# A change to a kernel

A Trainium2 kernel in Tile. Each change is traced through the code before it is run; then its result is given, and at the end why.

## The inputs

From the reference program:

~~~python
D_MODEL = 2048
BATCH = 1
SEQ = 512
DEPTH = 1
DEC_BATCH = 8
DEC_SEQ = 4
PAST_LEN = 4096
PAGE_SIZE = 128
D_MIX = D_MODEL
N_MIXERS = 4
D_GROUP = D_MIX // N_MIXERS
N_SUB = 4
D_SUB = D_GROUP // N_SUB
D_IN = 8 * D_GROUP
CHUNK = 128
CONV_B_WIDTH = 31
POOL_WINDOWS = (2, 4, 8, 16)
POOL_PREV = max(POOL_WINDOWS) - 1
SCONV_WIDTH = 3
FFN_CONV_WIDTH = 3
D_FF = ((8 * D_MODEL // 3 + 127) // 128) * 128
N_MEM = 256
N_XHEADS = 4
D_XHEAD = 128
D_X = N_XHEADS * D_XHEAD
EPS = 1e-6
kernel_name = "hybrid_parallel_group_decoder_step"
_drawn_inputs = setup_inputs
def setup_inputs(seed: int = 0) -> dict:
    key = jax.random.key(seed)
    ks = iter(jax.random.split(key, 48))
    def nrm(shape, scale=1.0):
        return jax.random.normal(next(ks), shape, jnp.float32) * scale
    def gain(shape):
        return 1.0 + nrm(shape, 0.02)
    L = DEPTH
    return {
        'x_prompt': nrm((BATCH, SEQ, D_MODEL)),
        'x_sample': nrm((DEC_BATCH, DEC_SEQ, D_MODEL)),
        'cache_mem_k': nrm((L, DEC_BATCH, N_MEM, D_X)),
        'cache_mem_v': nrm((L, DEC_BATCH, N_MEM, D_X)),
        'state_conv_b': nrm((L, DEC_BATCH, CONV_B_WIDTH - 1, D_GROUP), 0.5),
        'state_pool': nrm((L, DEC_BATCH, POOL_PREV, D_GROUP)),
        'state_sconv': nrm((L, DEC_BATCH, SCONV_WIDTH - 1, D_GROUP), 0.5),
        'state_ffn_conv': nrm((L, DEC_BATCH, FFN_CONV_WIDTH - 1, 2 * D_FF)),
        'mem_prompt': nrm((BATCH, N_MEM, D_MODEL)),
        'g_mix_pre': gain((L, D_MODEL)),
        'g_mix_post': gain((L, D_MODEL)),
        'g_mem': gain((L, D_MODEL)),
        'g_x_pre': gain((L, D_MODEL)),
        'g_x_post': gain((L, D_MODEL)),
        'g_ffn_pre': gain((L, D_MODEL)),
        'g_ffn_post': gain((L, D_MODEL)),
        'w_in': nrm((L, D_MODEL, D_IN), D_MODEL ** -0.5),
        'w_out': nrm((L, D_MIX, D_MODEL), D_MIX ** -0.5),
        'a_norm_g': gain((L, D_GROUP)),
        'a_ws': nrm((L, N_SUB, CHUNK, CHUNK), CHUNK ** -0.5),
        'a_bs': 1.0 + nrm((L, N_SUB, CHUNK), 0.01),
        'b_conv_w': nrm((L, CONV_B_WIDTH, D_GROUP), CONV_B_WIDTH ** -0.5),
        'b_conv_b': nrm((L, D_GROUP), 0.02),
        'b_gn_g': gain((L, D_GROUP)),
        'b_gn_b': nrm((L, D_GROUP), 0.02),
        'c_lin': nrm((L, N_SUB, D_SUB, D_SUB), D_SUB ** -0.5),
        'c_scale': gain((L, D_GROUP)),
        'd_conv_w': nrm((L, SCONV_WIDTH, D_GROUP), SCONV_WIDTH ** -0.5),
        'w_xq': nrm((L, D_MODEL, D_X), D_MODEL ** -0.5),
        'w_xk': nrm((L, D_MODEL, D_X), D_MODEL ** -0.5),
        'w_xv': nrm((L, D_MODEL, D_X), D_MODEL ** -0.5),
        'w_xo': nrm((L, D_X, D_MODEL), D_X ** -0.5),
        'w_up': nrm((L, D_MODEL, 2 * D_FF), D_MODEL ** -0.5),
        'f_conv_w': nrm((L, FFN_CONV_WIDTH, 2 * D_FF), FFN_CONV_WIDTH ** -0.5),
        'w_down': nrm((L, D_FF, D_MODEL), D_FF ** -0.5),
    }
def setup_inputs(seed=0):
    import zlib
    import numpy as np
    out = dict(_drawn_inputs(seed))
    spreads = {}
    factors = {'g_mix_post': 3.621,
     'g_mem': 2.911,
     'g_x_pre': 4.641,
     'g_x_post': 12.811,
     'g_ffn_pre': 7.688,
     'g_ffn_post': 21.689,
     'a_norm_g': 9.049,
     'a_bs': 8.0,
     'b_conv_b': 5.071,
     'b_gn_g': 8.0,
     'b_gn_b': 8.0,
     'c_scale': 7.467}
    for name, (base, spread) in spreads.items():
        noise = np.random.default_rng([zlib.crc32(name.encode()), seed]).standard_normal(out[name].shape)
        drawn = base * np.exp(spread * noise) if base else spread * noise
        out[name] = __import__('jax').numpy.asarray(drawn.astype(out[name].dtype))
    for name, factor in factors.items():
        out[name] = (out[name] * factor).astype(out[name].dtype)
    return out
~~~

## The kernel

This version passes the check below. Parts that the changes do not touch are left out, as marked.

~~~python
from contextlib import ExitStack
import numpy as np
import concourse.bass as bass
import concourse.tile as tile
from concourse import bacc, mybir
from concourse._compat import with_exitstack
from concourse.bass_utils import run_bass_kernel_spmd
F32 = mybir.dt.float32
F32R = mybir.dt.float32r
AF = mybir.ActivationFunctionType
ALU = mybir.AluOpType
AX = mybir.AxisListType
P = 128
NP = 512
NS = 32
NT = NP + NS
HA = 256
DM = 2048
KD = DM // P
NG = 4
W31 = 31
WINS = (2, 4, 8, 16)
DFF = 5504
NF = DFF // P
LAST = ((0, 288), (288, NT))
FB = 8
BLOCKS = (8, 8, 8, 8, 7, 4)
NMEM = 256
EPS = 1e-6
RAW, WHL = 4, 8
NH = NT // 2
WARM = 6
NFORM = 7
QS = 128 ** -0.5
G_MIX_PRE, G_MIX_POST, G_MEM, G_X_PRE, G_X_POST, G_FFN_PRE, G_FFN_POST = range(7)
CV_BW, CV_BB, CV_GG, CV_GB, CV_AG, CV_CS, CV_DW = 0, 124, 128, 132, 136, 140, 144
@with_exitstack
def trunk_kernel(ctx: ExitStack, tc: tile.TileContext, I, O):
    nc = tc.nc
    dma = nc.sync.dma_start
    const = ctx.enter_context(tc.tile_pool(name="const", bufs=1))
    movp = ctx.enter_context(tc.tile_pool(name="movp", bufs=1))
    wp = ctx.enter_context(tc.tile_pool(name="wp", bufs=1))
    psm = ctx.enter_context(tc.tile_pool(name="psm", bufs=3, space=bass.MemoryType.PSUM))
    dram = ctx.enter_context(tc.tile_pool(name="dram", bufs=1, space=bass.MemoryType.DRAM))
    psa = ctx.enter_context(tc.tile_pool(name="psa", bufs=2, space=bass.MemoryType.PSUM))
    ffp = ctx.enter_context(tc.tile_pool(name="ffp", bufs=1))
    trunk = ctx.enter_context(ExitStack())
    resp = [trunk.enter_context(tc.tile_pool(name="resp", bufs=1))]
    def mov(name, dt=F32):
        return movp.tile([P, NT], dt, tag="mov", bufs=32, name=name)
    def res(name, dt=F32):
        return resp[0].tile([P, NT], dt, tag="res", bufs=16, name=name)
    def tmp(name):
        return movp.tile([P, 562], F32, tag="tmp", bufs=7, name=name)
    def mm_ps(name):
        return psm.tile([P, 1024], F32, tag="mm", name=name)
    def aux_ps(name):
        return psa.tile([P, 512], F32, tag="aux", name=name)
    def flat(ps):
        return ps[:, HA:HA + NT]
    def split(hi, lo, src, scale=None):
        if scale is None:
            nc.scalar.activation(hi, src, AF.Copy)
            nc.vector.tensor_tensor(lo, src, hi.bitcast(F32), op=ALU.subtract)
        else:
            nc.scalar.activation(hi, src, AF.Copy, scale=scale)
            nc.vector.scalar_tensor_tensor(lo, src, scale, hi.bitcast(F32), op0=ALU.mult, op1=ALU.subtract)
    def pair_tiles(name):
        return tuple(wp.tile([P, 1024], F32R, tag=f"w{x}", bufs=WHL // 2, name=f"{name}{x}") for x in "hl")
    class Weights:
        def __init__(self, ahead=WHL - 1):
            self.specs, self.held, self.made, self.used, self.ahead = [], {}, 0, 0, ahead
            self.open = None
        def add(self, src, kind="split", n=512, fresh=False):
            self.specs.append((src, kind, n, fresh))
        def pair(self, fresh):
            if self.open is None or fresh:
                self.open = pair_tiles(f"w{self.made}")
                return tuple(t[:, :512] for t in self.open)
            w, self.open = tuple(t[:, 512:] for t in self.open), None
            return w
        def fill(self, upto):
            while self.made < min(upto, len(self.specs)):
                src, kind, n, fresh = self.specs[self.made]
                if kind == "tmp":
                    raw = tmp(f"rawt{self.made}")[:, :512]
                else:
                    raw = wp.tile([P, 512], F32, tag="raw", bufs=RAW, name=f"raw{self.made}")
                dma(raw[:, :n], src)
                w = raw
                if kind == "split":
                    w = self.pair(fresh)
                elif kind == "mov":
                    w = (mov(f"wh{self.made}", F32R), mov(f"wl{self.made}", F32R))
                if kind in ("split", "mov"):
                    split(w[0][:, :n], w[1][:, :n], raw[:, :n])
                self.held[self.made] = w
                self.made += 1
        def next(self):
            self.fill(self.used + 1 + self.ahead)
            self.used += 1
            return self.held.pop(self.used - 1)
    W = Weights()
    C = Weights(RAW - 1)
    background = []
    def pause(cost):
        return cost, lambda: None
    credit = [0.0]
    def spend(budget):
        credit[0] += budget
        while background and credit[0] > 0:
            cost, f = background.pop(0)
            f()
            credit[0] -= cost
        if not background or budget > 1e6:
            credit[0] = 0.0
    HALVES = ((0, HA, 256, 512), (HA, NT, 512, 800))
    def mm6(ps, w, x, start, stop, k=0, halves=HALVES):
        wh, wl = (t[:, k * P:(k + 1) * P] for t in w)
        xh, xl = x
        for q, (a_, b_) in enumerate(((wh, xh), (wh, xl), (wl, xh))):
            for a, b, pa, pb in halves:
                nc.tensor.matmul(ps[:, pa:pb], lhsT=a_, rhs=b_[:, a:b], start=start and q == 0, stop=stop and q == 2)
    def add_project(src, ms, group, order=range(4)):
        for grp in ([ms[:group]] if group > 1 else []) + [[m] for m in (ms[group:] if group > 1 else ms)]:
            for kc in order:
                for m in grp:
                    W.add(src(m, kc))
    def project(ms, getx, evac, group, order=(0, 1, 2, 3), budget=1.2, ahead=0, at_step=None):
        seq = [kc * 4 + kk for kc in order for kk in range(4)]
        at_step = at_step or {}
        for gi, grp in enumerate(([ms[:group]] if group > 1 else []) + [[m] for m in (ms[group:] if group > 1 else ms)]):
# ... lines 134 to 158 left out
    gains = const.tile([P, 7, KD], F32, name="gains")
    dma(gains, I["gains"])
    warm = const.tile([P, 1], F32, name="warm")
    nc.gpsimd.memset(warm, 0.0)
    nc.scalar.activation(warm, warm, AF.Sigmoid)
    ident = const.tile([P, P], F32, name="ident")
    onesd = const.tile([P, P], F32, name="onesd")
    nc.gpsimd.memset(onesd, 1.0 / DM)
    mhalf = const.tile([P, 8], F32, name="mhalf")
    nc.gpsimd.memset(mhalf, -0.5)
    ss = const.tile([P, NT], F32, name="ss")
    rb = const.tile([P, NT], F32, name="rb")
    rb2 = const.tile([P, NT], F32, name="rb2")
    ss2 = rb2
    def gain(which, k):
        return gains[:, which, k:k + 1]
    def rstd_tokens(srcs, name, mean=onesd):
        n = srcs[0].shape[1]
        at = [min(a, n - P) for a in range(0, n, P)]
        pt = aux_ps(f"pt_{name}")
        r = const.tile([P, 5], F32, tag="rt", bufs=3, name=f"r_{name}")
# ... lines 180 to 187 left out
    def broadcast_tokens(r, dst, name):
        n = dst.shape[1]
        for a in range(0, n, 512):
            pb = aux_ps(f"pb_{name}_{a}")
            b = min(n, a + 512)
            for c in range(a, b, P):
                w = min(P, n - c)
                nc.tensor.matmul(pb[:, c - a:c - a + w], lhsT=r[:, c // P:c // P + 1].broadcast_to((P, P)),
                                 rhs=ident[:, P - w:], start=True, stop=True)
            nc.vector.tensor_copy(dst[:, a:b], pb[:, :b - a])
    def rstd(srcs, dst, name, mean=onesd):
        r = []
        return (lambda: r.append(rstd_tokens(srcs, name, mean))), (lambda: broadcast_tokens(r[0], dst, name))
    def add_square(src, dst, first, name, eng=None):
        if first:
            nc.scalar.activation(dst, src, AF.Square)
        else:
            n = src.shape[1]
            sq = tmp(f"sq_{name}")
            nc.scalar.activation(sq[:, :n], src, AF.Square)
            (eng or nc.vector).tensor_tensor(dst, dst, sq[:, :n], op=ALU.add)
    bms = [8, 12, 9, 13, 10, 14, 11, 15]
    dms = [m for i in range(NG) for m in (20 + i, 28 + i, 24 + i)]
    yorder = (3, 0, 2, 1)
    blocks = [list(range(sum(BLOCKS[:i]), sum(BLOCKS[:i + 1]))) for i in range(len(BLOCKS))]
    win, wout, wxk, wxq = (lambda m, kc, n=n: I[n][m, kc] for n in ("w_in", "w_out", "w_xk", "w_xq"))
    wup = lambda m, kc: I["w_up"][m, kc // 2][:, kc % 2 * 512:(kc % 2 + 1) * 512]
    add_project(win, bms, 3)
    add_project(win, [4, 5, 6, 7, *dms, 0, 1, 2, 3, 16, 17, 18, 19], 1)
    add_project(wout, list(range(KD)), 3, yorder)
    add_project(wxk, list(range(NG)), 1)
    for k in range(KD):
        W.add(I["w_xv"][k])
    add_project(wxq, list(range(NG)), 3)
    for j in range(8):
        for a2 in range(2):
# ... lines 224 to 229 left out
    for m in range(KD):
        W.add(I["w_xo"][m])
    warm_up = [m for i in range(WARM) for m in (i, NF + i)]
    add_project(wup, warm_up[:-3], 3)
    add_project(wup, warm_up[-3:], 3)
    def add_down():
        for bi, blk in enumerate(blocks):
            if blk is blocks[-1]:
                for m in range(KD):
                    W.add(I["w_down"][9, m], "split" if m < WHL else "mov", fresh=m == 0)
            else:
                for ms in [range(3)] + [[m] for m in range(3, KD)]:
                    for kc in range(2):
                        for m in ms:
                            if len(blk) == FB or kc == 0:
                                W.add(I["w_down"][bi * 2 + kc, m])
                            else:
                                W.add(I["w_down_3"][m], n=3 * P)
    xs = [None] * KD
    xraw = [None] * KD
    def square_x(k):
        add_square(xraw[k], ss, k == 0, f"x{k}")
    def get_x(k):
        if xs[k] is None:
            xr = xraw[k] = res(f"x{k}")
            dma(xr, I["xT"][k])
            xs[k] = (mov(f"xh{k}", F32R), mov(f"xl{k}", F32R))
            split(*xs[k], xr, gain(G_MIX_PRE, k))
            if k > 3:
                square_x(k)
            if k == KD - 1:
                dma(ident, I["ident"])
        return xs[k]
    ys = [None] * KD
    mems = [None] * KD
    with tc.tile_pool(name="ph1", bufs=1) as ph:
        cv = ph.tile([P, 156], F32, name="cv")
        onesm = ph.tile([P, P], F32, name="onesm")
        nc.gpsimd.memset(onesm, 1.0 / P)
        def col(off, i):
            return cv[:, off + i:off + i + 1]
        def smp(t):
            return t[:, NP:NT].rearrange("p (b t) -> p b t", b=8)
        def ext_tile(name, hist, state, i):
            n = NP + hist
            if hist == 30:
                e = ph.tile([P, 814], F32, tag="extb", bufs=4, name=name)
            else:
                e = ph.tile([P, 680], F32, tag="ext", bufs=2, name=name)
            nc.gpsimd.memset(e[:, 0:hist], 0.0)
            es = e[:, n:n + 8 * (hist + 4)].rearrange("p (b t) -> p b t", b=8)
            dma(es, state[i])
            return e, es
        hold = {}
        exts = {}
        def early_b(m, ps):
            hold[m] = tmp(f"b{m}")[:, :NT]
            nc.scalar.activation(hold[m], flat(ps), AF.Copy)
# ... lines 288 to 303 left out
        def mixer_b(i):
# ... lines 305 to 308 left out
            def tap(t):
                w = col(CV_BW, i * W31 + t)
                if t == W31 - 1:
                    nc.vector.tensor_scalar(acc[:, :NP], e[:, t:t + NP], w, col(CV_BB, i), op0=ALU.mult, op1=ALU.add)
                    nc.vector.tensor_scalar(accs, es[:, :, t:t + 4], w, col(CV_BB, i), op0=ALU.mult, op1=ALU.add)
                else:
                    nc.vector.scalar_tensor_tensor(acc[:, :NP], e[:, t:t + NP], w, acc[:, :NP],
                                                   op0=ALU.mult, op1=ALU.add)
                    nc.vector.scalar_tensor_tensor(accs, es[:, :, t:t + 4], w, accs, op0=ALU.mult, op1=ALU.add)
            def center():
                for a_, b_ in ((0, NP), (NP, NT)):
                    mp = aux_ps(f"bmean{i}_{a_}")
                    nc.tensor.matmul(mp[:, :b_ - a_], lhsT=onesm, rhs=acc[:, a_:b_], start=True, stop=True)
                    nc.vector.tensor_tensor(acc[:, a_:b_], acc[:, a_:b_], mp[:, :b_ - a_], op=ALU.subtract)
                got["sq"] = tmp(f"bsq{i}")[:, :NT]
                nc.scalar.activation(got["sq"], acc, AF.Square)
            def norm():
                got["r"] = rstd_tokens([got["sq"]], f"gn{i}", onesm)
            def norm2():
                broadcast_tokens(got["r"], got["sq"], f"gn{i}")
            def scaled():
                nc.vector.tensor_tensor(acc, acc, got["sq"], op=ALU.mult)
                got["sg"] = tmp(f"bsg{i}")[:, :NT]
                nc.scalar.activation(got["sg"], acc, AF.Sigmoid, scale=col(CV_GG, i), bias=col(CV_GB, i))
                nc.scalar.activation(acc, acc, AF.Identity, scale=col(CV_GG, i), bias=col(CV_GB, i))
            def gate():
                nc.vector.tensor_tensor(acc, acc, got["sg"], op=ALU.mult)
# ... lines 336 to 346 left out
        def n3():
            n2()
            for m in bms[:3]:
                evac_b(m)
        project(bms, get_x, lambda m, ps: early_b(m, ps) if m in bms[:3] else evac_b(m, ps), 3, ahead=4,
                at_step={(1, 3): n1, (1, 5): n3})
        inv = ph.tile([P, 15], F32, name="inv")
        dma(inv, I["inv"])
        clin = ph.tile([P, NG, P], F32, name="clin")
        dma(clin, I["clin"])
        wsT = ph.tile([P, NG, P], F32, name="wsT")
        dma(wsT, I["wsT"])
        bsB = ph.tile([P, NG, P], F32, name="bsB")
        dma(bsB, I["bs"].unsqueeze(0).broadcast_to((P, NG, P)))
        wsS = ph.tile([NS, NG, 8, 4], F32, name="wsS")
        dma(wsS, I["wsS"])
        bsS = ph.tile([P, NG, NS], F32, name="bsS")
        dma(bsS, I["bsS"].unsqueeze(0).broadcast_to((P, NG, NS)))
        gvB = ph.tile([NS, 512], F32, name="gvB")
# ... lines 366 to 375 left out
        def evac_v(m, ps):
            i = m - 4
            vt[i] = res(f"v{i}")
            nc.vector.tensor_tensor(vt[i], flat(ps), rb, op=ALU.mult)
        def gating():
            vn = [None] * 5
            def rows(c):
# ... lines 383 to 386 left out
                st = const.tile([P, 6], F32, tag="bst", bufs=2, name=f"bst{c}")
                mv = const.tile([P, 2], F32, tag="bmv", bufs=2, name=f"bmv{c}")
                r = const.tile([P, 1], F32, tag="brs", bufs=2, name=f"brs{c}")
# ... lines 390 to 393 left out
                vn[c] = ph.tile([n, 512], F32, name=f"vn{c}")
                nc.vector.tensor_scalar(vn[c], tp[:n], mv[:n, 0:1], r[:n], op0=ALU.subtract, op1=ALU.mult)
            def mixed(h):
                zp = aux_ps(f"z{h}")
                for c in range(4):
                    nc.tensor.matmul(zp[:, c * P:(c + 1) * P], lhsT=vn[c][:, h * P:(h + 1) * P], rhs=wsT[:, h],
                                     start=True, stop=True)
                zt[h] = res(f"zt{h}")
                nc.vector.scalar_tensor_tensor(
                    zt[h][:, :NP].rearrange("p (c i) -> p c i", c=4), zp.rearrange("p (c i) -> p c i", c=4),
                    col(CV_AG, h), bsB[:, h].unsqueeze(1).broadcast_to((P, 4, P)), op0=ALU.mult, op1=ALU.add)
            def samples():
                zs = aux_ps("zs")
                for h in range(NG):
                    nc.tensor.matmul(zs[:, h * NS:(h + 1) * NS], lhsT=vn[4][:, h * P:(h + 1) * P],
                                     rhs=wsS[:, h].rearrange("p b t -> p (b t)"), start=True, stop=True)
                for h in range(NG):
                    nc.vector.scalar_tensor_tensor(zt[h][:, NP:NT], zs[:, h * NS:(h + 1) * NS], col(CV_AG, h),
                                                   bsS[:, h], op0=ALU.mult, op1=ALU.add)
                nc.vector.tensor_tensor(gvB, gvB, vn[4], op=ALU.mult)
                dma(O["chunk_v_s"], gvB)
            return ([(1.2, lambda c=c: rows(c)) for c in range(5)] + [pause(3.0)] +
                    [(0.8, lambda h=h: mixed(h)) for h in range(NG)] + [(1.2, samples)])
        def evac_u(m, ps):
            t = tmp(f"u{m}")[:, :NT]
            nc.vector.tensor_tensor(t, flat(ps), rb, op=ALU.mult)
            nc.vector.tensor_tensor(zt[m], zt[m], t, op=ALU.mult)
            ys[m] = zt[m]
# ... lines 422 to 454 left out
        def evac_c(m, ps):
# ... lines 456 to 464 left out
            while step < w:
                nxt = ph.tile([P, 680], F32, tag="pool", bufs=2, name=f"pl{i}_{step}")
# ... lines 467 to 478 left out
            def linear():
                for a, b in ((0, NP), (NP, NT)):
                    pp = aux_ps(f"cl{i}_{a}")
                    nc.tensor.matmul(pp[:, :b - a], lhsT=clin[:, i], rhs=t[:, a:b], start=True, stop=True)
                    nc.scalar.activation(ys[8 + i][:, a:b], pp[:, :b - a], AF.Copy, scale=col(CV_CS, i))
# ... lines 484 to 496 left out
        def get_y(k):
            if yx[k] is None:
                yx[k] = (mov(f"yh{k}", F32R), mov(f"yl{k}", F32R))
                split(*yx[k], ys[k])
            return yx[k]
        def evac_mix(m, ps):
            mix[m] = res(f"mix{m}")
            nc.scalar.activation(mix[m], flat(ps), AF.Copy)
            add_square(mix[m], ss, m == 0, f"m{m}")
        project([0, 1, 2], get_y, evac_mix, 3, yorder, budget=0,
                at_step={(0, 3 + i): f for i, f in enumerate(last)})
    aux16 = [trunk.enter_context(tc.tile_pool(name="aux16", bufs=1))]
    def auxu(name, dt=F32):
        return aux16[0].tile([P, NT], dt, tag="aux", bufs=16, name=name)
    att = ctx.enter_context(ExitStack())
    atp = att.enter_context(tc.tile_pool(name="att", bufs=1))
    KT = atp.tile([P, NG, NMEM], F32, name="KT")
    VV = atp.tile([P, 2, 512], F32, name="VV")
# ... lines 515 to 517 left out
    def mem_load(k):
        got[k] = tmp(f"memr{k}")[:, :NMEM]
        dma(got[k], I["memT"][k])
    def mem_tile(k):
        if k + 2 < KD:
            mem_load(k + 2)
        t = auxu(f"mem{k}", F32R)
        mems[k] = (t[:, 0:NMEM], t[:, NMEM:2 * NMEM])
        split(*mems[k], got[k], gain(G_MEM, k))
        add_square(got[k], ssm, k == 0, f"mem{k}")
    def mem_norm():
        got["rm"] = rstd_tokens([ssm], "mem")
    def mem_norm2():
        broadcast_tokens(got["rm"], rbm, "mem")
# ... lines 532 to 534 left out
    project(list(range(3, KD)), get_y, evac_mix, 1, yorder, budget=0.5)
# ... lines 536 to 541 left out
    def x_load(k):
        if k < KD:
            xr[k] = tmp(f"xr{k}")[:, :NT]
            dma(xr[k], I["xT"][k])
    def get_hx(k):
        if hx[k] is None:
            x_load(k + 3)
            nc.vector.tensor_tensor(mix[k], mix[k], rb, op=ALU.mult)
            nc.vector.scalar_tensor_tensor(mix[k], mix[k], gain(G_MIX_POST, k), xr[k], op0=ALU.mult, op1=ALU.add)
            hx[k] = (mov(f"hh{k}", F32R), mov(f"hl{k}", F32R))
            split(*hx[k], mix[k], gain(G_X_PRE, k))
            add_square(h1[k], ss, k == 0, f"h{k}", nc.gpsimd)
        return hx[k]
# ... lines 555 to 586 left out
    def diag4(t, j):
        return (t[:, 4 * j:4 * j + 516].rearrange("p (a c) -> p a c", c=129)[:, :, 0:P]
                .rearrange("p a (t q) -> p a t q", q=NS)[:, :, :, 0])
    def evac_q(m, ps):
        q[m] = tmp(f"q{m}")[:, :NT]
        if m < 3:
            nc.scalar.activation(q[m], flat(ps), AF.Copy, scale=QS)
        else:
            nc.vector.scalar_tensor_tensor(q[m], flat(ps), QS, rb2, op0=ALU.mult, op1=ALU.mult)
    def scale_q():
        hn2()
        for m in range(3):
            nc.vector.tensor_tensor(q[m], q[m], rb2, op=ALU.mult)
    del background[:]
    hn1, hn2 = rstd([ss], rb2, "h")
    project(list(range(NG)), get_hx, evac_q, 3, ahead=4, at_step={(1, 1): hn1, (1, 4): scale_q})
    def softmax_rows(p, sc, nq, name):
        mx = const.tile([P, 4], F32, tag="mx", bufs=2, name=f"mx_{name}")
        sm = const.tile([P, 4], F32, tag="sm", bufs=2, name=f"sm_{name}")
        nc.vector.tensor_reduce(mx[:, :nq], sc, axis=AX.X, op=ALU.max, negate=True)
        for j in range(nq):
            nc.scalar.activation(p[j], sc[:, j], AF.Exp, bias=mx[:, j:j + 1], accum_out=sm[:, j:j + 1])
        nc.vector.reciprocal(sm[:, :nq], sm[:, :nq])
        for j in range(nq):
            nc.vector.tensor_scalar(p[j], p[j], sm[:, j:j + 1], None, op0=ALU.mult)
    pTs = {}
    prs = {}
    ot = [(mov(f"oh{h}", F32R), mov(f"ol{h}", F32R)) for h in range(NG)]
    def scores(h, hf):
        sc = mm_ps(f"sc{h}_{hf}")[:, :512].rearrange("p (c m) -> p c m", c=2)
        for c in range(2):
            t = hf * HA + c * P
            nc.tensor.matmul(sc[:, c], lhsT=q[h][:, t:t + P], rhs=KT[:, h], start=True, stop=True)
        pr = mov(f"pr{h}_{hf}")
        prs[h, hf] = [pr[:, c * NMEM:(c + 1) * NMEM] for c in range(2)]
        softmax_rows(prs[h, hf], sc, 2, f"{h}_{hf}")
    def turned(h, hf):
        pTs[h, hf] = mov(f"pT{h}_{hf}")
        tp = aux_ps(f"tp{h}_{hf}")
        for mt in range(2):
            for c in range(2):
                nc.tensor.transpose(tp[:, mt * HA + c * P:mt * HA + (c + 1) * P],
                                    prs[h, hf][c][:, mt * P:(mt + 1) * P], ident)
        nc.scalar.activation(pTs[h, hf][:, :512], tp, AF.Copy)
    def values(h, hf):
        op = aux_ps(f"op{h}_{hf}")[:, :HA]
        sl = slice(hf * HA, (hf + 1) * HA)
        for mt in range(2):
            nc.tensor.matmul(op, lhsT=VV[:, mt, h * P:(h + 1) * P], rhs=pTs[h, hf][:, mt * HA:(mt + 1) * HA],
                             start=mt == 0, stop=mt == 1)
        split(ot[h][0][:, sl], ot[h][1][:, sl], op)
    sps = mm_ps("sps")
    qm = []
    def sample_queries(j):
        qm.append(mov(f"qm{j}"))
        nc.gpsimd.memset(qm[j], 0.0)
        c = NP + 16 * (j % 2)
        nc.gpsimd.tensor_copy(diag4(qm[j], j), q[j // 2][:, c:c + 16].rearrange("p (a t) -> p a t", a=4))
    def sample_scores(j):
        for a2 in range(2):
            kt = C.next()
            for a in range(2):
                c = (2 * a2 + a) * P
                nc.tensor.matmul(sps[:, :NMEM], lhsT=qm[j][:, c:c + P], rhs=kt[:, a * NMEM:(a + 1) * NMEM],
                                 start=j == 0 and a2 == 0 and a == 0, stop=j == 7 and a2 == 1 and a == 1)
    xa = [auxu(f"xa{m}") for m in range(KD)]
    def output(m, hf):
        a, b, pa, pb = HALVES[hf]
        ps = mm_ps(f"xo{m}_{hf}")
        w = W.next()
        for h in range(NG):
            mm6(ps, w, ot[h], h == 0, h == NG - 1, h, HALVES[hf:hf + 1])
        if hf == 1 and m > 13:
            nc.scalar.activation(xa[m][:, a:b], ps[:, pa:pb], AF.Copy)
        else:
            nc.vector.tensor_copy(xa[m][:, a:b], ps[:, pa:pb])
        add_square(xa[m][:, a:b], ss[:, a:b], m == 0, f"xa{m}_{hf}", nc.gpsimd if m < KD - 2 else nc.vector)
        W.fill(W.used + WHL - 1)
    h2 = h1
    h2d = [dram.tile([P, NT], F32, name=f"h2_{k}") for k in range(KD)]
    fx = [None] * KD
    fx_done = set()
    def get_fx(k, hf):
        a, b = HALVES[hf][:2]
        if (k, hf) not in fx_done:
            fx_done.add((k, hf))
            if fx[k] is None:
                fx[k] = (mov(f"fxh{k}", F32R), mov(f"fxl{k}", F32R))
            nc.vector.tensor_tensor(xa[k][:, a:b], xa[k][:, a:b], rb[:, a:b], op=ALU.mult)
            nc.vector.scalar_tensor_tensor(h2[k][:, a:b], xa[k][:, a:b], gain(G_X_POST, k), h2[k][:, a:b],
                                           op0=ALU.mult, op1=ALU.add)
            split(fx[k][0][:, a:b], fx[k][1][:, a:b], h2[k][:, a:b], gain(G_FFN_PRE, k))
            add_square(h2[k][:, a:b], ss[:, a:b], k == 0, f"h2{k}_{hf}", nc.gpsimd)
            if hf == 1:
# ... lines 681 to 683 left out
    def sample_probs():
        s4p = aux_ps("s4p")
        for mt in range(2):
            nc.tensor.transpose(s4p[:, mt * P:(mt + 1) * P], s3[:, mt * P:(mt + 1) * P], ident)
        for j in range(8):
            pm.append(mov(f"pm{j}"))
            nc.gpsimd.memset(pm[j], 0.0)
            for mt, t in ((0, qm[j]), (1, pm[j])):
                src = s4p[:, mt * P:(mt + 1) * P].rearrange("p (t q) -> p q t", q=NS)
                nc.vector.tensor_copy(diag4(t, j), src[:, 4 * j:4 * j + 4])
# ... lines 694 to 700 left out
    for j in range(8):
        if j > 5:
            C.ahead = 0
        sample_scores(j)
        W.fill(W.used + max(0, j - 1))
        for f, *a in between[j]:
            f(*a)
    s3 = mov("s3")[:, :NMEM]
    softmax_rows([s3], sps[:, :NMEM].rearrange("p (a b) -> p a b", a=1), 1, "s")
    between = {1: [(scores, 2, 1)], 3: [(scores, 3, 1)], 5: [(sample_probs,)], 7: [(turned, 0, 1)], 8: [(turned, 1, 1)],
               9: [(turned, 2, 1)], 10: [(turned, 3, 1)], 12: [(values, 0, 1)], 14: [(values, 1, 1)]}
    W.ahead = 0
    for m in range(KD):
        output(m, 0)
        for f, *a in between.get(m, ()):
            f(*a)
        if m == 13:
            C.ahead = RAW
            C.fill(C.used + C.ahead)
    W.ahead = WHL - 1
    xa1, xa2 = rstd([ss[:, :HA]], rb[:, :HA], "xa0")
    sop = aux_ps("sop")
    for j in range(8):
# ... lines 724 to 734 left out
        if j == 2:
            xa2()
            background.extend([(1.05, lambda k=k: get_fx(k, 0)) for k in range(KD)])
    so = mov("so")[:, :P]
    nc.scalar.activation(so, sop[:, :P], AF.Copy)
    values(2, 1)
# ... lines 741 to 744 left out
    for h in range(NG):
        split(*(t[:, NP:NT].rearrange("p (b t) -> p b t", b=8) for t in ot[h]), sov[:, h])
    for m in range(KD):
        output(m, 1)
# ... lines 749 to 755 left out
    fcw = ffp.tile([P, 2 * NF, 3], F32, name="fcw")
    dma(fcw, I["fcw"])
    facc = [None] * KD
    fd = [dram.tile([P, NT], F32, name=f"fd{i}") for i in range(NF)]
    def smp6(t):
        return t[:, NP + 2:562].rearrange("p (b t) -> p b t", b=8)
    def smp4(t):
        return t[:, NP:NT].rearrange("p (b t) -> p b t", b=8)
    states = {}
    def state_tiles(i):
        n = i // FB
        if n not in states:
            nb = min(FB, NF - n * FB)
            st = ffp.tile([P, FB, 2, 8, 2], F32, tag="fst", bufs=2, name=f"fst{n}")
            dma(st[:, :nb], I["st_f"][:, n * FB:n * FB + nb])
            nst = ffp.tile([P, FB, 2, 8, 2], F32, tag="fns", bufs=2, name=f"fns{n}")
            nsp = ffp.tile([P, FB, 2, 2], F32, tag="fnp", bufs=2, name=f"fnp{n}")
            states[n] = st, nst, nsp
        return states[n], i % FB
    def up_tile(m):
        gu, i = divmod(m, NF)
        (st, _, _), j = state_tiles(i)
        e = tmp(f"fe{m}")
        nc.gpsimd.memset(e[:, 0:2], 0.0)
        nc.gpsimd.tensor_copy(smp6(e)[:, :, 0:2], st[:, j, gu])
        return e
    gate = {}
    def conv(m, e):
        gu, i = divmod(m, NF)
        (_, nst, nsp), j = state_tiles(i)
        nc.gpsimd.tensor_copy(nst[:, j, gu], smp6(e)[:, :, 4:6])
        nc.gpsimd.tensor_copy(nsp[:, j, gu], e[:, NP:NP + 2])
        full = tmp(f"fa{m}")
        acc = full[:, :560]
        nc.scalar.activation(acc, e[:, 0:560], AF.Copy, scale=fcw[:, m, 0:1])
        for t in (1, 2):
            nc.vector.scalar_tensor_tensor(acc, e[:, t:560 + t], fcw[:, m, t:t + 1], acc, op0=ALU.mult, op1=ALU.add)
        if gu == 0:
            nc.scalar.activation(acc, acc, AF.Silu)
        gate[i, gu] = full
        if (i, 1 - gu) in gate:
            g, u = gate.pop((i, 0)), gate.pop((i, 1))
            f = tmp(f"f{i}")[:, :NT]
            nc.vector.tensor_tensor(f[:, :NP], u[:, :NP], g[:, :NP], op=ALU.mult)
            u, g = (t[:, NP + 2:562].rearrange("p (b t) -> p b t", b=8)[:, :, 0:4] for t in (u, g))
            nc.vector.tensor_tensor(smp4(f), u, g, op=ALU.mult)
            dma(fd[i], f)
            n, nb = i // FB, min(FB, NF - i // FB * FB)
            if i == n * FB + nb - 1:
                dma(O["ffn_s"][:, n * FB:n * FB + nb], nst[:, :nb])
                dma(O["ffn_p"][:, n * FB:n * FB + nb], nsp[:, :nb])
    early = {}
    def early_up(m, ps):
        e = early[m] = up_tile(m)
        nc.scalar.activation(e[:, 2:2 + NP], flat(ps)[:, :NP], AF.Copy)
        nc.scalar.activation(smp6(e)[:, :, 2:6], smp4(flat(ps)), AF.Copy)
    def evac_up(m, ps=None):
        e = up_tile(m) if ps else early[m]
        es = smp6(e)[:, :, 2:6]
        src, src_s = (flat(ps)[:, :NP], smp4(flat(ps))) if ps else (e[:, 2:2 + NP], es)
        nc.vector.tensor_tensor(e[:, 2:2 + NP], src, rb2[:, :NP], op=ALU.mult)
        nc.vector.tensor_tensor(es, src_s, smp4(rb2), op=ALU.mult)
        conv(m, e)
# ... lines 819 to 830 left out
        for at, (kk, g) in enumerate(steps):
# ... lines 832 to 834 left out
            mm6(pss[g], wsv[kc][g], get_fx(k, hf), k == 0, k == KD - 1, kk, HALVES[hf:hf + 1])
            if (si, at) in hooks:
                hooks[si, at]()
            if si == 7 and kk == 3:
                early_up(grp[g], pss[g])
    def normed():
        hb2()
        for m in grp:
            evac_up(m)
    trunk.close()
    fastp = ctx.enter_context(ExitStack())
    movx = fastp.enter_context(tc.tile_pool(name="movx", bufs=1, reuse_waits="tile"))
    rawx = fastp.enter_context(tc.tile_pool(name="rawx", bufs=1, reuse_waits="tile"))
    def rx(name):
        return rawx.tile([P, 2 * NT], F32, tag="rx", bufs=8, name=name)
    taken = [0]
    def form_tile(name):
        taken[0] += 1
        if taken[0] <= 24:
            return movx.tile([P, NT], F32R, tag="movx", bufs=24, name=name)
        return mov(name, F32R)
    T = [[None] * 4 for _ in range(NFORM)]
    xa_, xb_ = {}, {}
    def halves(t):
        return t.rearrange("p (a t) -> p a t", a=2)
    def x_in(d):
        for x, o in ((xa_, 0), (xb_, 8)):
            x[d] = rx(f"x{o}_{d}")
            for j in range(2):
                dma(x[d][:, j * NT:(j + 1) * NT], h2d[2 * d + o + j])
    def x_norm(d, o, j):
        t = (xb_ if o else xa_)[d][:, j * NT:(j + 1) * NT]
        nc.vector.scalar_tensor_tensor(t, t, gain(G_FFN_PRE, 2 * d + o + j), rb2, op0=ALU.mult, op1=ALU.mult)
    def x_form(d, n, blocks_of):
        b11, b12, b21, b22, t3 = blocks_of(d)
        if n == 3:
            nc.vector.tensor_tensor(b12, b12, b11, op=ALU.subtract)
        if n == 5:
            nc.vector.tensor_tensor(t3, b22, b12, op=ALU.subtract)
        if n == 4:
            nc.vector.tensor_tensor(b22, b22, b12, op=ALU.subtract)
        if n == 6:
            nc.vector.tensor_tensor(b21, b21, b22, op=ALU.subtract)
        src = (b11, b21, b22, b12, b22, t3, b21)[n]
        T[n][d] = h, l = form_tile(f"t{n}h{d}"), form_tile(f"t{n}l{d}")
        nc.scalar.activation(halves(h), src, AF.Copy)
        nc.vector.tensor_tensor(halves(l), src, halves(h).bitcast(F32), op=ALU.subtract)
    t3s = {}
    def x_blocks(d):
        if d not in t3s:
            t3s[d] = tmp(f"t3_{d}")[:, :NT]
        a, b = halves(xa_[d]), halves(xb_[d])
        return a[:, :, :NH], a[:, :, NH:], b[:, :, :NH], b[:, :, NH:], halves(t3s[d])
    def x_work(d):
        return ([(0.1, lambda: x_in(d)), pause(3.0)] +
                [(0.75, lambda o=o, j=j: x_norm(d, o, j)) for o in (0, 8) for j in range(2)] +
                [(0.75 if n < 3 else 1.45, lambda n=n: x_form(d, n, x_blocks)) for n in (0, 1, 2, 5, 3, 4, 6)])
    x_todo = [[f for _, f in x_work(d)] for d in range(4)]
    def start_forms():
        background.extend(x_work(0) + x_work(1)[:10])
# ... lines 895 to 899 left out
    steps_of[0, 13] = steps_of[0, 13] + late[14 * len(late) // 15:]
    project(warm_up[-3:], lambda k: fx[k], evac_up, 3,
            at_step={k: (lambda fs_=v: [f() for f in fs_]) for k, v in steps_of.items()})
    raws, made = {}, {}
    def load(i):
        for n, m, kh in (("A11", i, 0), ("A21", NF + i, 0), ("A22", NF + i, 1), ("A12", i, 1)):
            raws[i, n] = rx(f"{n}_{i}")[:, :1024]
            dma(raws[i, n], I["w_up"][m, kh])
    def split_form(i, n, raw):
        made[i, n] = pair_tiles(f"{n}_{i}")
        split(*made[i, n], raw)
    def make(i, n):
        def tt(out, a, b, op):
            nc.vector.tensor_tensor(out, a, b, op=op)
        if n == "S1":
            raws[i, n] = rx(f"S1_{i}")[:, :1024]
            tt(raws[i, n], raws[i, "A21"], raws[i, "A22"], ALU.add)
        if n == "S2":
            raws[i, n] = rx(f"S2_{i}")[:, :1024]
            tt(raws[i, n], raws[i, "S1"], raws[i, "A11"], ALU.subtract)
        if n == "S3":
            raws[i, n] = raws[i, "A21"]
            tt(raws[i, n], raws[i, "A11"], raws[i, "A21"], ALU.subtract)
        split_form(i, n, raws[i, n])
        if n == "A12":
            raws[i, "S4"] = raws[i, "A12"]
            tt(raws[i, "S4"], raws[i, "A12"], raws[i, "S2"], ALU.subtract)
        if n == "S2" and i + 1 < NF:
            load(i + 1)
    order = [(WARM, "A11")]
    for i in range(WARM, NF):
        order += [(i, "S1"), (i, "S2"), (i, "A12"), (i, "S3")] + [(i + 1, "A11")] * (i + 1 < NF) + [(i, "A22"), (i, "S4")]
    of_form = {"A11": 0, "A12": 1, "S4": 2, "S1": 3, "S2": 4, "S3": 5, "A22": 6}
    banks, kept, es_ = {}, {}, {}
    def keep(i, n, bank):
        kept[i, n] = wp.tile([P, 512], F32, tag="raw", bufs=RAW, name=f"{n}_{i}")[:, :NH]
        nc.scalar.activation(kept[i, n], bank, AF.Copy)
    def last_half(e, bank, add):
        nc.vector.tensor_tensor(e[:, 2 + NH:2 + NP], bank[:, :NP - NH], add[:, :NP - NH], op=ALU.add)
        nc.vector.tensor_tensor(smp6(e)[:, :, 2:6], bank[:, NP - NH:].rearrange("p (b t) -> p b t", b=8),
                                add[:, NP - NH:].rearrange("p (b t) -> p b t", b=8), op=ALU.add)
    def product(i, n):
        if n == "A11":
            ab = mm_ps(f"ab{i}")
            banks[i, "a"], banks[i, "b"] = ab[:, :NH], ab[:, 512:512 + NH]
        if n == "S1":
            banks[i, "c"] = aux_ps(f"c{i}")[:, :NH]
        bank = banks[i, {"A12": "b", "S1": "c", "S4": "c"}.get(n, "a")]
        wh, wl = made.pop((i, n))
        start = n in ("A11", "A12", "S1")
        for k in range(8):
            th, tl = (t[:, k % 2 * NH:(k % 2 + 1) * NH] for t in T[of_form[n]][k // 2])
            for q, (w, t) in enumerate(((wh, th), (wh, tl), (wl, th))):
                nc.tensor.matmul(bank, lhsT=w[:, k * P:(k + 1) * P], rhs=t, start=start and k == 0 and q == 0,
                                 stop=k == 7 and q == 2, skip_group_check=True)
        if n == "A11":
            keep(i, "t1", bank)
        elif n == "S2":
            keep(i, "u2", bank)
        elif n == "A12":
            es_[i, 0] = up_tile(i)
            nc.vector.tensor_tensor(es_[i, 0][:, 2:2 + NH], bank, kept.pop((i, "t1")), op=ALU.add)
        elif n == "S3":
            keep(i, "u3", bank)
            es_[i, 1] = up_tile(NF + i)
            last_half(es_[i, 1], banks[i, "c"], kept.pop((i, "u3")))
        elif n == "A22":
            nc.scalar.activation(es_[i, 1][:, 2:2 + NH], bank, AF.Copy)
            conv(NF + i, es_.pop((i, 1)))
        elif n == "S4":
            last_half(es_[i, 0], bank, kept.pop((i, "u2")))
            conv(i, es_.pop((i, 0)))
    load(WARM)
    todo = list(order)
    for at, (i, n) in enumerate(order):
        while len(order) - len(todo) < min(at + 4, len(order)):
            make(*todo.pop(0))
        product(i, n)
    fastp.close()
    down = ctx.enter_context(ExitStack())
    resp[0] = down.enter_context(tc.tile_pool(name="resp2", bufs=1, reuse_waits="tile"))
    aux16[0] = down.enter_context(tc.tile_pool(name="facc", bufs=1, reuse_waits="tile"))
    add_down()
    fss = {}
    def hidden(bi):
        fss[bi] = []
        for i in blocks[bi]:
            f = tmp(f"fr{i}")[:, :NT]
            dma(f, fd[i])
            fss[bi].append(tuple((res if bi == len(blocks) - 1 else mov)(f"f{x}{i}", F32R) for x in "hl"))
            split(*fss[bi][-1], f)
    hidden(0)
    for bi, blk in enumerate(blocks):
        nb = len(blk)
        if bi + 1 < len(blocks):
            hidden(bi + 1)
        fs = fss[bi]
        if bi < len(blocks) - 1:
            grp = list(range(3))
            pss = [mm_ps(f"dn{bi}_{m}") for m in grp]
            for kc in range(2):
                ws = [W.next() for m in grp]
                for kk in range(min(4, nb - kc * 4)):
                    k = kc * 4 + kk
                    for w, ps in zip(ws, pss):
                        mm6(ps, w, fs[k], k == 0, k == nb - 1, kk)
            for m in range(KD):
# ... lines 1007 to 1020 left out
        else:
# ... lines 1022 to 1024 left out
            def product(ps, q, m, k, half):
                a, b = half
                mm6(ps, wl[m], fs[k], k == 0, k == nb - 1, k, ((a, b, q * 512, q * 512 + b - a),))
            def evac_last(ps, q, m, half, last):
# ... lines 1029 to 1032 left out
                if m > 0:
                    sq = aux16[0].tile([P, 288], F32, tag="sqf", bufs=3, name=f"sqf{m}_{a}")[:, :b - a]
# ... lines 1035 to 1041 left out
            def premultiply(m, half):
                f = facc[m][:, half[0]:half[1]]
                nc.scalar.activation(f, f, AF.Copy, scale=gain(G_FFN_POST, m))
            ypair = {}
            def out(k, half, eng):
# ... lines 1047 to 1054 left out
                if n not in ypair:
                    ypair[n] = [wp.tile([P, 512], F32, tag="raw", bufs=RAW, name=f"yp{n}"), set()]
# ... lines 1057 to 1062 left out
            for half in LAST:
# ... lines 1064 to 1066 left out
                if not last:
                    pss = [mm_ps(f"dl{i}") for i in range(3)]
                    for k0, k1 in ((0, nb - 1), (nb - 1, nb)):
                        for ms in ([0, 1, 2, 3], [4, 5]) if k0 == 0 else ([0, 1, 2, 3, 4, 5],):
                            while len(wl) <= ms[-1]:
                                wl.append(W.next())
                            for k in range(k0, k1):
                                for m in ms:
# ... lines 1075 to 1080 left out
                for ms in pairs:
                    ps = mm_ps(f"dl{ms[0]}_{a}")
                    for q, m in enumerate(ms):
                        if not last:
                            wl.append(W.next())
                        for k in range(nb):
                            product(ps, q, m, k, half)
# ... lines 1088 to 1096 left out
                if not last:
                    for m in range(KD):
                        hy.append(mov(f"h2r{m}") if m < 14 else res(f"h2r{m}"))
                        dma(hy[m], h2d[m])
                norm = rstd([ss[:, a:b], *sq], rb[:, a:b], f"f{a}")
# ... lines 1102 to 1109 left out
def _pack(w, kc=4):
    k, m = w.shape
    n = k // (kc * P)
    return np.ascontiguousarray(w.reshape(n, kc, P, m // P, P).transpose(3, 0, 2, 1, 4)).reshape(m // P, n, P, kc * P)
def kernel(**inputs):
# ... lines 1115 to 1118 left out
    def chan(v, n=NG):
        v = v.reshape(v.shape[:-1] + (n, P))
        return c(np.moveaxis(np.moveaxis(v, -1, 0), -1, 1))
    def state(s, width):
        t = s.shape[1]
        o = np.zeros((NG, P, 8, width), f32)
        o[..., :t] = s.reshape(8, t, NG, P).transpose(2, 3, 0, 1)
        return o
# ... lines 1127 to 1134 left out
    ins = {
# ... lines 1136 to 1140 left out
        "inv": np.tile((1.0 / np.arange(1, 16)).astype(f32), (P, 1)),
# ... lines 1142 to 1149 left out
        "st_s": state(x["state_sconv"][0], 6),
        "st_f": c(x["state_ffn_conv"][0].reshape(8, 2, 2, NF, P).transpose(4, 3, 2, 0, 1)),
        "fcw": c(x["f_conv_w"][0].reshape(3, 2 * NF, P).transpose(2, 1, 0)),
        "cacheK": c(x["cache_mem_k"][0].reshape(2, 4, NMEM, NG, P).transpose(3, 0, 4, 1, 2)).reshape(8, P, 4 * NMEM),
        "cacheV": c(x["cache_mem_v"][0].reshape(2, 4, 2, P, NG, P).transpose(4, 0, 3, 1, 2, 5)).reshape(8, P, 4 * NMEM),
# ... lines 1155 to 1164 left out
    outs = {
        "yT": (KD, P, NT), "mem_k": (NG, P, NMEM), "mem_v": (2, P, 512),
        "conv_b_p": (NG, P, 30), "pool_p": (NG, P, 15), "sconv_p": (NG, P, 2), "ffn_p": (P, NF, 2, 2),
        "conv_b_s": (NG, P, 8, 30), "pool_s": (NG, P, 8, 15), "sconv_s": (NG, P, 8, 2), "ffn_s": (P, NF, 2, 8, 2),
        "chunk_v_s": (NS, 512),
    }
    nc = bacc.Bacc("TRN2", target_bir_lowering=False, num_devices=1, dynamic_dma_scratch_size=1024)
    I = {k: nc.dram_tensor("in_" + k, a.shape, F32, kind="ExternalInput").ap() for k, a in ins.items()}
    O = {k: nc.dram_tensor("out_" + k, s, F32, kind="ExternalOutput").ap() for k, s in outs.items()}
# ... lines 1174 to 1178 left out
    def back_p(a):
        return c(a.transpose(2, 0, 1).reshape(1, 1, a.shape[2], 512))
    def back_s(a):
        return c(a.transpose(2, 3, 0, 1).reshape(1, 8, a.shape[3], 512))
# ... lines 1183 to 1194 left out
~~~

## The check

Each version is built for the chip and then run in the instruction-level simulator with its race detector on. The run must end, and the outputs must be finite and agree with the reference within bounds. A version can fail by a data race, a semaphore race, a deadlock, NaN or inf, wrong values, a read of memory that it has not written, or a refusal by the build. The simulator fills memory that was never written with NaN and refuses most reads of bytes that still belong to an earlier tile. Tile gives a tile its slot at its first write; tiles of one tag take their slots in the order in which the code first writes them, while other ready work may be reordered; a deadlock over slots is found when the kernel is built. The race detector takes semaphore waits and drains, with what follows from them, as order. Queue order serves between TensorE's matmuls and transposes, except in the row-tile case below; on another engine it does not order a compute instruction's write after an earlier compute instruction's read, whatever the distance. It also counts as data races, when nothing orders them, two engines on one PSUM bank and 32-partition quadrant, reads included; two matmuls from different row tiles of one tiling mode into one bank and quadrant; and two Pool instructions in which different Q7 cores both read or both write the same 16 partitions, the cores being counted from each operand's start partition. A wait on an engine's compute instruction covers its earlier compute instructions. Most reads of SBUF or PSUM bytes last written under another tensor's name are refused, padding included.

## Change 1, to the kernel above

~~~diff
--- before.py
+++ after.py
@@ -47,8 +47,12 @@
     ffp = ctx.enter_context(tc.tile_pool(name="ffp", bufs=1))
     trunk = ctx.enter_context(ExitStack())
     resp = [trunk.enter_context(tc.tile_pool(name="resp", bufs=1))]
+    mov_order, mov_at = list(range(32)), [0]
+    def mov_slot(j, name, dt=F32):
+        return movp.tile([P, NT], dt, tag=f"mov{j}", bufs=1, name=name)
     def mov(name, dt=F32):
-        return movp.tile([P, NT], dt, tag="mov", bufs=32, name=name)
+        mov_at[0] += 1
+        return mov_slot(mov_order[(mov_at[0] - 1) % 32], name, dt)
     def res(name, dt=F32):
         return resp[0].tile([P, NT], dt, tag="res", bufs=16, name=name)
     def tmp(name):
@@ -847,12 +851,13 @@
     rawx = fastp.enter_context(tc.tile_pool(name="rawx", bufs=1, reuse_waits="tile"))
     def rx(name):
         return rawx.tile([P, 2 * NT], F32, tag="rx", bufs=8, name=name)
-    taken = [0]
-    def form_tile(name):
+    taken, slots = [0], {}
+    def form_tile(n, d, x):
         taken[0] += 1
         if taken[0] <= 24:
-            return movx.tile([P, NT], F32R, tag="movx", bufs=24, name=name)
-        return mov(name, F32R)
+            return movx.tile([P, NT], F32R, tag="movx", bufs=24, name=f"t{n}{x}{d}")
+        slots[n, d, x] = mov_order[mov_at[0] % 32]
+        return mov(f"t{n}{x}{d}", F32R)
     T = [[None] * 4 for _ in range(NFORM)]
     xa_, xb_ = {}, {}
     def halves(t):
@@ -876,7 +881,7 @@
         if n == 6:
             nc.vector.tensor_tensor(b21, b21, b22, op=ALU.subtract)
         src = (b11, b21, b22, b12, b22, t3, b21)[n]
-        T[n][d] = h, l = form_tile(f"t{n}h{d}"), form_tile(f"t{n}l{d}")
+        T[n][d] = h, l = form_tile(n, d, "h"), form_tile(n, d, "l")
         nc.scalar.activation(halves(h), src, AF.Copy)
         nc.vector.tensor_tensor(halves(l), src, halves(h).bitcast(F32), op=ALU.subtract)
     t3s = {}
@@ -912,23 +917,20 @@
         def tt(out, a, b, op):
             nc.vector.tensor_tensor(out, a, b, op=op)
         if n == "S1":
-            raws[i, n] = rx(f"S1_{i}")[:, :1024]
-            tt(raws[i, n], raws[i, "A21"], raws[i, "A22"], ALU.add)
+            raws[i, "S"] = rx(f"S_{i}")[:, :1024]
+            tt(raws[i, "S"], raws[i, "A21"], raws[i, "A22"], ALU.add)
         if n == "S2":
-            raws[i, n] = rx(f"S2_{i}")[:, :1024]
-            tt(raws[i, n], raws[i, "S1"], raws[i, "A11"], ALU.subtract)
+            tt(raws[i, "S"], raws[i, "S"], raws[i, "A11"], ALU.subtract)
         if n == "S3":
-            raws[i, n] = raws[i, "A21"]
-            tt(raws[i, n], raws[i, "A11"], raws[i, "A21"], ALU.subtract)
-        split_form(i, n, raws[i, n])
+            tt(raws[i, "A21"], raws[i, "A11"], raws[i, "A21"], ALU.subtract)
+        split_form(i, n, raws[i, {"S1": "S", "S2": "S", "S3": "A21", "S4": "A12"}.get(n, n)])
         if n == "A12":
-            raws[i, "S4"] = raws[i, "A12"]
-            tt(raws[i, "S4"], raws[i, "A12"], raws[i, "S2"], ALU.subtract)
+            tt(raws[i, "A12"], raws[i, "A12"], raws[i, "S"], ALU.subtract)
         if n == "S2" and i + 1 < NF:
             load(i + 1)
-    order = [(WARM, "A11")]
+    order = [(WARM, "A11"), (WARM, "S1")]
     for i in range(WARM, NF):
-        order += [(i, "S1"), (i, "S2"), (i, "A12"), (i, "S3")] + [(i + 1, "A11")] * (i + 1 < NF) + [(i, "A22"), (i, "S4")]
+        order += [(i, "S2"), (i, "A12"), (i, "S3")] + [(i + 1, "A11"), (i + 1, "S1")] * (i + 1 < NF) + [(i, "A22"), (i, "S4")]
     of_form = {"A11": 0, "A12": 1, "S4": 2, "S1": 3, "S2": 4, "S3": 5, "A22": 6}
     banks, kept, es_ = {}, {}, {}
     def keep(i, n, bank):
@@ -969,18 +971,38 @@
         elif n == "S4":
             last_half(es_[i, 0], bank, kept.pop((i, "u2")))
             conv(i, es_.pop((i, 0)))
+    early_free = [(n, d) for n in (0, 3, 4, 1) for d in range(4) if (n, d, "h") in slots]
+    late_free = [(n, d) for n in (5, 6, 2) for d in range(4) if (n, d, "h") in slots]
+    fss = {0: []}
+    f_raw = []
+    def f_load(j):
+        if j % 2 == 0:
+            f_raw.append(rx(f"fr{j}"))
+        dma(f_raw[-1][:, j % 2 * NT:(j % 2 + 1) * NT], fd[blocks[0][j]])
+    def f_split(j):
+        fss[0].append(tuple(mov_slot(slots[(*early_free[j], x)], f"f{x}{blocks[0][j]}", F32R) for x in "hl"))
+        split(*fss[0][-1], f_raw[j // 2][:, j % 2 * NT:(j % 2 + 1) * NT])
     load(WARM)
     todo = list(order)
     for at, (i, n) in enumerate(order):
         while len(order) - len(todo) < min(at + 4, len(order)):
             make(*todo.pop(0))
         product(i, n)
+        if i == NF - 1:
+            if n == "S1":
+                for j in range(8):
+                    f_load(j)
+            for j in {"S2": (0, 1), "A12": (2, 3), "S3": (4, 5), "A22": (6, 7)}.get(n, ()):
+                f_split(j)
+            if n == "A22":
+                add_down()
+                W.fill(W.used + 5)
+    mov_order[:] = [slots[(*nd, x)] for nd in early_free + late_free for x in "hl"]
+    mov_at[0] = 16
     fastp.close()
     down = ctx.enter_context(ExitStack())
     resp[0] = down.enter_context(tc.tile_pool(name="resp2", bufs=1, reuse_waits="tile"))
     aux16[0] = down.enter_context(tc.tile_pool(name="facc", bufs=1, reuse_waits="tile"))
-    add_down()
-    fss = {}
     def hidden(bi):
         fss[bi] = []
         for i in blocks[bi]:
@@ -988,7 +1010,6 @@
             dma(f, fd[i])
             fss[bi].append(tuple((res if bi == len(blocks) - 1 else mov)(f"f{x}{i}", F32R) for x in "hl"))
             split(*fss[bi][-1], f)
-    hidden(0)
     for bi, blk in enumerate(blocks):
         nb = len(blk)
         if bi + 1 < len(blocks):
~~~

### Trace

1. Hunks.
- a. `mov` becomes 32 tags `mov0..mov31`, bufs=1, taken round-robin through `mov_order`.
- b. `form_tile(n, d, x)` records in `slots` the tag of each form beyond the 24 `movx` tiles.
- c. `x_form` uses the new signature.
- d. `make`: S1 and S2 share one `rx` tile "S"; S3 and S4 are renamed in place.
- e. `order`: (i+1,"S1") moves ahead of (i,"A22"), (i,"S4"); touches `aux` PSUM banks, `wh`/`wl` pairs, `rx`.
- f. New `f_load` (`rx`, reads `fd[0..7]`), `f_split` (reuses `mov` tags), early `add_down()` and `W.fill`; `mov_order` rewritten, `mov_at` = 16.
- g. `add_down()`, `fss = {}`, `hidden(0)` removed from the down phase.

2. Forms count. 7 forms × 4 d × 2 = 56 tiles; 24 in `movx`, 32 through `mov`, one per tag. `x_work` makes forms in the order 0,1,2,5,3,4,6. `start_forms` queues `x_work(0)` and `x_work(1)[:10]`: 6 preparatory items plus forms 0,1,2,5. That gives 14 + 8 = 22 tiles, and the next form takes the last two. If that is (3,1), `slots` holds (4,1), (6,1) and all of d=2,3. Then `early_free` = (0,2),(0,3),(3,2),(3,3),(4,1),(4,2),(4,3),(1,2),(1,3): nine entries; `late_free` seven; 16 pairs, 32 tags. The order of `late` is in lines 895 to 899, left out.

3. Hunk a: does strict round-robin block where a free pool did not? A `mov` tile now waits for the release of the tile requested 32 calls earlier, not for any free slot.
- Calls 0..31: `xs`. Calls 32..63: `yx`, in `yorder`; all `xs` readers finish in the earlier projections. Calls 64..95: `hx`, on tags of `yx`; the wout projection is written before the q projection.
- Calls 96..103: `ot` on tags 0..7, first written in `values`, last read in `output(m, 1)`.
- Printed calls between `ot` and the first `fx`: `qm` 8, `pr` 8, `pT` 8, `s3` 1, `pm` 8 = 33. Only 24 tags (8..31) remain before the counter wraps. So the 25th of these calls lands on tag 0, the tag of `ot[0][0]`.

4. Which tile is the 25th? By line 720: `sample_scores(j)` needs all 8 `qm`. `output(m, 0)` needs `ot[h][:, 0:HA]` for all h, so `scores`, `turned`, `values` for hf=0 come before it: 4 `pr` + 4 `pT`. The second `between` holds `scores` (2,1), (3,1) only, so (0,1), (1,1) come earlier: 2 more. The first `between` is left out, but these counts follow from the printed uses. Total 18, `s3` is the 19th, `pr2_1` the 20th (m=1), `pr3_1` the 21st (m=3). At m=5 `sample_probs` takes `pm0..pm7` as 22nd to 29th: tags 29, 30, 31, 0, 1, 2, 3, 4. Any `mov` call in left-out lines shifts which tile wraps, not whether one does.

5. Can `pm3` get tag `mov0`? Its previous tile in that tag is `oh0`, written by `values(0, 0)` before `output(0, 0)`, so it holds the single slot. Its release needs every accessor, including `mm6(ps, w, ot[h], ...)` in `output(15, 1)` and `split(*(t[:, NP:NT]... for t in ot[h]), sov[:, h])`. HALVES[1] covers columns 256..544, so `output(m, 1)` reads columns NP:NT, written by that split from `sov`. `so` is copied from `sop`, and `pm` exists to feed the sample value matmuls into `sop` (lines 724 to 734 and 741 to 744 left out). On that dataflow: `memset(pm[3])` waits for release of `oh0`, which waits on the split, which waits on `sop`, which waits on `pm[3]`. A cycle.

6. A cycle on printed lines alone. Continuing the count, `turned(0..3, 1)` at m=7..10 takes the 30th to 33rd: tags 5, 6, 7, 8. `pT0_1` lands on tag 5 = `ol2` (order oh0, ol0, oh1, ol1, oh2, ol2, oh3, ol3). `ol2` is released after `output(m, 1)`, whose `mm6` reads `ot[0][:, 256:544]`; `values(0, 1)` writes columns 256..512 of it from `pTs[0, 1]`. So `nc.scalar.activation(pTs[h, hf][:, :512], tp, ...)` waits for `ol2`, whose last readers need `values(0, 1)`, which reads `pT0_1`. Calls 25 to 32 all sit on `ot` tags and all are `pm` or hf=1 `pT` tiles, each upstream of `output(m, 1)`. With the shared tag of 32 slots, dead `hx`, `qm`, `pr` slots served these requests; with bufs=1 per tag none can. The cycle holds on every schedule, and a slot deadlock is found at build.

7. Hunk d. `tt(S, S, A11)` overwrites S after `split_form(i,"S1")` has read it on ScalarE and VectorE; Tile tracks that write-after-read on the tile. Values: S = A21+A22, then minus A11 = S2; A12 − S = S4 after the A12 split; A11 − A21 = S3. The formulas equal the old ones.

8. `rx` slots, 8. At `make(i,"S2")` live: A11, A21, A22, A12, S of i = 5, and `load(i+1)` asks 4: 9. The fourth, `A12_{i+1}`, waits until `make(i,"S3")` frees A11 and A21, which needs nothing from i+1. `S_{i+1}` follows after S_i is freed in `make(i,"A12")`. At the last trip `f_load` takes 4 tiles beside at most 5 of i=42, and S3 frees two. No cycle seen.

9. Hunk e, PSUM. `c{i+1}` is opened while `c{i}` waits for S4: two `aux` tiles, bufs=2, separate banks. `start` on S1(i+1) clears only its own bank (the Trainium skill, "PSUM — Partial Sum Buffer": the zero region is the output's bank), so S4 still accumulates on c{i}. `c{i+2}` needs `c{i}`, released by `last_half` at S4(i), which precedes it in `order`.

10. Hunk f. `product(42,"S1")` comes after A11(42), the last read of form 0, and is the last read of form 3. `f_split` 0,1 at S2 use form 0 tags, 2,3 at A12 form 3, 4,5 at S3 and 6 at A22 form 4, 7 form 1: all after their last readers. `fd[0..7]` were written by `conv` long before. `W.fill(W.used + 5)` takes pair tiles while `made[42,"S4"]` is held; that product depends on none of them. `mov_at` = 16 starts `hidden(1)` at `early_free[8]` and `late_free`, free after S4(42).

11. Weighing. Steps 7 to 10 close without a fault. Steps 4 to 6 give a slot cycle in the attention phase that is certain given the call count (33 printed `mov` calls against 24 free tags while `ot` lives). It is met at build, ahead of anything in the simulator. The forecast is a deadlock.

Verdict before the run: it deadlocks (chance of passing: 3 in 100).

### Result

The version deadlocked.

~~~text
DeadlockException: Deadlock detected!
Tile fst2_13979 (needed by I-13980, InstDMACopy from kernel.py::774) is waiting for a slot of tag 'fst' of pool 'ffp' (bufs=2); all of that tag's slots are held by fst0_9953, fst1_12005.
Tile pm3_8533 (needed by I-8534, InstMemset from kernel.py::694) is waiting for a slot of tag 'mov0' of pool 'movp' (bufs=1); all of that tag's slots are held by oh0_8108.
Tile pm4_8537 (needed by I-8538, InstMemset from kernel.py::694) is waiting for a slot of tag 'mov1' of pool 'movp' (bufs=1); all of that tag's slots are held by ol0_8109.
Tile pm5_8541 (needed by I-8542, InstMemset from kernel.py::694) is waiting for a slot of tag 'mov2' of pool 'movp' (bufs=1); all of that tag's slots are held by oh1_8110.
Tile pm6_8545 (needed by I-8546, InstMemset from kernel.py::694) is waiting for a slot of tag 'mov3' of pool 'movp' (bufs=1); all of that tag's slots are held by ol1_8111.
Tile pm7_8549 (needed by I-8550, InstMemset from kernel.py::694) is waiting for a slot of tag 'mov4' of pool 'movp' (bufs=1); all of that tag's slots are held by oh2_8112.
Tile pT0_1_8597 (needed by I-8603, InstActivation from kernel.py::634) is waiting for a slot of tag 'mov5' of pool 'movp' (bufs=1); all of that tag's slots are held by ol2_8113.
Tile tp1_1_8626 (needed by I-8627, InstMatmult from kernel.py::632) is waiting for a slot of tag 'aux' of pool 'psa' (bufs=2); all of that tag's slots are held by s4p_8518, tp0_1_8598.
Tile raw24_8850 (needed by I-8851, InstDMACopy from kernel.py::94) is waiting for a slot of tag 'raw' of pool 'wp' (bufs=4); all of that tag's slots are held by raw16_8762, raw18_8766, raw20_8820, raw22_8832.
If the tiles on a line above must be live at the same time, raise bufs= for their tag or give some of them another tag.
  line 1195, in kernel: with tile.TileContext(nc) as tc:
~~~

## Trying a fix

Steps 4 to 6 found it: `pm3` to `pm7` wait in `mov0` to `mov4` for `oh0` to `oh2`, and `pT0_1` in `mov5` for `ol2`. A repair that keeps the single-slot tags must give the attention tiles tags by lifetime, since `qm` outlives `sample_probs` too.

~~~diff
--- before.py
+++ after.py
@@ -622,9 +622,9 @@
             t = hf * HA + c * P
             nc.tensor.matmul(sc[:, c], lhsT=q[h][:, t:t + P], rhs=KT[:, h], start=True, stop=True)
-        pr = mov(f"pr{h}_{hf}")
+        pr = mov_slot((24 if hf else 16) + h, f"pr{h}_{hf}")
         prs[h, hf] = [pr[:, c * NMEM:(c + 1) * NMEM] for c in range(2)]
         softmax_rows(prs[h, hf], sc, 2, f"{h}_{hf}")
     def turned(h, hf):
-        pTs[h, hf] = mov(f"pT{h}_{hf}")
+        pTs[h, hf] = mov_slot((28 if hf else 20) + h, f"pT{h}_{hf}")
         tp = aux_ps(f"tp{h}_{hf}")
         for mt in range(2):
@@ -643,5 +643,5 @@
     qm = []
     def sample_queries(j):
-        qm.append(mov(f"qm{j}"))
+        qm.append(mov_slot(8 + j, f"qm{j}"))
         nc.gpsimd.memset(qm[j], 0.0)
         c = NP + 16 * (j % 2)
@@ -691,5 +691,5 @@
             nc.tensor.transpose(s4p[:, mt * P:(mt + 1) * P], s3[:, mt * P:(mt + 1) * P], ident)
         for j in range(8):
-            pm.append(mov(f"pm{j}"))
+            pm.append(mov_slot(16 + j, f"pm{j}"))
             nc.gpsimd.memset(pm[j], 0.0)
             for mt, t in ((0, qm[j]), (1, pm[j])):
@@ -710,5 +710,5 @@
         for f, *a in between[j]:
             f(*a)
-    s3 = mov("s3")[:, :NMEM]
+    s3 = mov_slot(28, "s3")[:, :NMEM]
     softmax_rows([s3], sps[:, :NMEM].rearrange("p (a b) -> p a b", a=1), 1, "s")
     between = {1: [(scores, 2, 1)], 3: [(scores, 3, 1)], 5: [(sample_probs,)], 7: [(turned, 0, 1)], 8: [(turned, 1, 1)],
@@ -740,5 +740,5 @@
             xa2()
             background.extend([(1.05, lambda k=k: get_fx(k, 0)) for k in range(KD)])
-    so = mov("so")[:, :P]
+    so = mov_slot(29, "so")[:, :P]
     nc.scalar.activation(so, sop[:, :P], AF.Copy)
     values(2, 1)
~~~

`ot` keeps tags 0 to 7 and `qm` 8 to 15; `pm` follows the dead hf=0 tiles on 16 to 23; hf=1 `pr` and `pT` share 24 to 31 with `s3` and `so`. The counter stands at 104, so 32 `fx` tiles take each tag once, those of `ot` last, and the forms follow. Left-out `mov` calls after `so`, or a fault in the early down phase, remain the risk; a pass is likelier. Chance of passing: 77 in 100.

The patched version passed the check.

The run confirms the repaired attention tags and, since the patched version passed, the rest of the change with them, though no hunk alone; it was not run on a chip. The patch cures the fault and keeps the single-slot tags. Free slot choice stays given up, as in change 1: each of the moved tiles waits for one named holder. The tags in the message bear out the count of calls up to `pT0_1`; that no left-out line takes `mov` after it was a guess.

## Why change 1 failed

The deciding rule comes from the message and the code: a single-slot tag stays held until its tile's last access, so a request upstream of that access can never be met.

Before the change, `tag="mov", bufs=32` protected these lines: a request took any released slot, whichever tile had held it.

On a chip. The build stops while the instructions are being ordered, so no program exists and nothing reaches a chip.

The trace in hindsight. Steps 4 to 6 decided it.

Step 6, "dead `hx`, `qm`, `pr` slots": `qm` is live there, since `sample_probs` writes `qm[j]` after each `pm[j]` memset.

Step 8, "waits until `make(i,"S3")` frees A11 and A21": in code order `make(i,"A12")` frees S first, so `A12_{i+1}` can take that slot and `S_{i+1}` waits for S3.

Steps 4 and 5 rested partly on left-out lines, steps 2 and 10 on a guess about `late`. The failing version never ran; the patched version keeps the hunks of steps 7 to 10, and its pass agrees with their conclusions without testing any of them alone.

To carry over. When a shared tag of many slots is replaced by single-slot tags taken round-robin, number every allocation through the whole kernel. At each wrap, check whether any access of the previous holder depends on the new tile.
